# A change to a kernel

A Trainium2 kernel in Tile. Each change is traced through the code before it is run; then its result is given, and at the end why.

## The inputs

From the reference program:

~~~python
D_MODEL = 2048
BATCH = 1
SEQ = 256
DEPTH = 1
HEAD_DIM = 64
N_HEADS_TOTAL = D_MODEL // HEAD_DIM
MIX_WIDTH = N_HEADS_TOTAL * HEAD_DIM
N_NSA_HEADS = N_HEADS_TOTAL // 2
N_FOX_HEADS = N_HEADS_TOTAL - N_NSA_HEADS
NSA_GQA = 4
N_NSA_KV = N_NSA_HEADS // NSA_GQA
CMP_BLOCK = 32
CMP_STRIDE = 16
CMP_HIDDEN = 2 * HEAD_DIM
SLC_BLOCK = 64
SLC_TOP_N = 16
WINDOW = 512
Q_BLOCK = 128
SLC_Q_BLOCK = 64
REL_BUCKETS = 32
REL_MAX_DIST = 128
N_GROUPS = 4
EXPERTS_PER_GROUP = 8
N_EXPERTS = N_GROUPS * EXPERTS_PER_GROUP
EXPERT_TOP_K = 2
EXPERT_FF = D_MODEL // 4
NORM_EPS = 1e-6
NEG_INF = -1e30
FORCE_BONUS = 1e4
NSA_Q_COLS = N_NSA_HEADS * HEAD_DIM
NSA_KV_COLS = N_NSA_KV * HEAD_DIM
NSA_GATE_COLS = N_NSA_HEADS * 3
FOX_COLS = N_FOX_HEADS * HEAD_DIM
IN_SPLIT_SIZES = (NSA_Q_COLS,) + (NSA_KV_COLS,) * 6 + (NSA_GATE_COLS, FOX_COLS, FOX_COLS, FOX_COLS, N_FOX_HEADS)
IN_COLS = sum(IN_SPLIT_SIZES)
kernel_name = 'hybrid_nsa_fox_hmoe'
~~~

The reference program's inputs, by name, type and shape:

~~~text
x: float32 [1, 256, 2048]
attn_norm_w: float32 [1, 2048]
w_in: float32 [1, 2048, 5696]
cmp_pe_k: float32 [1, 32, 64]
cmp_pe_v: float32 [1, 32, 64]
cmp_k_w1: float32 [1, 2048, 128]
cmp_k_w2: float32 [1, 128, 64]
cmp_v_w1: float32 [1, 2048, 128]
cmp_v_w2: float32 [1, 128, 64]
rel_bias_table: float32 [32, 16]
fox_forget_b: float32 [1, 16]
nsa_out_norm_w: float32 [1, 1024]
fox_out_norm_w: float32 [1, 1024]
w_out: float32 [1, 2048, 2048]
ffn_norm_w: float32 [1, 2048]
router_group_w: float32 [1, 2048, 4]
router_group_b: float32 [1, 4]
router_expert_w: float32 [1, 2048, 32]
router_expert_b: float32 [1, 32]
expert_w_gate: float32 [1, 32, 2048, 512]
expert_w_up: float32 [1, 32, 2048, 512]
expert_w_down: float32 [1, 32, 512, 2048]
final_norm_w: float32 [2048]
~~~

## The kernel

This version passes the check below. Parts that the changes do not touch are left out, as marked.

~~~python
import math
from collections import deque
from contextlib import ExitStack
import numpy as np
import concourse.bass as bass
import concourse.tile as tile
from concourse import mybir
from concourse._compat import with_exitstack
F32 = mybir.dt.float32
F32R = mybir.dt.float32r
I32 = mybir.dt.int32
BF16 = mybir.dt.bfloat16
# ... lines 13 to 15 left out
PSUM = bass.MemoryType.PSUM
DRAM = bass.MemoryType.DRAM
P = 128
T = 256
D = 2048
# ... lines 21 to 24 left out
CAP = 64
# ... lines 26 to 37 left out
K_ID, K_IO, K_KEEP = 0, 128, 192
# ... lines 39 to 64 left out
def tile_kernel(ctx: ExitStack, tc: tile.TileContext, a: dict, out):
# ... lines 66 to 69 left out
    big = ctx.enter_context(tc.tile_pool(name="big", bufs=1, reuse_waits="tile"))
# ... lines 71 to 76 left out
    def bank(name, tag="b"):
        if tag == "o":
            return psa.tile([P, 512], F32, tag="o", name=name, bufs=1)
        return (psb if tag == "b" else psa).tile([P, 512], F32, tag=tag, name=name)
# ... lines 81 to 84 left out
    with tc.using_default_side("right"):
        fp = rt_st.enter_context(tc.tile_pool(name="fp", bufs=1))
        wk = rt_st.enter_context(tc.tile_pool(name="wk", bufs=2))
        ap_q = rt_st.enter_context(tc.tile_pool(name="ap_q", bufs=2))
    def m8(tag, name, shape, dt=F32):
        return big.tile([P, *shape], dt, tag=tag, name=name)
    def mm(o, l, r, start, stop):
        pe.matmul(o, l, r, start=start, stop=stop, skip_group_check=True)
    xs = [big.tile([P, D], F32, tag=f"s{t}", name=f"xs{t}") for t in range(2)]
# ... lines 94 to 103 left out
    ident = cst[:, K_ID:K_ID + P]
# ... lines 105 to 126 left out
    def stream_dma(i, part=None):
        if i >= len(items):
            return
        nm, src, _, _, jump = items[i]
        if not part:
            raws[i] = big.tile([P, 4, 512], F32, tag=f"r{i % 3}", name=f"raw_{nm}")
        dst, src = raws[i], src.rearrange("(k p) n -> p k n", p=P)
# ... lines 134 to 140 left out
    def stream_conv(h):
# ... lines 142 to 146 left out
        hi, lo = cv[:, 0], cv[:, 1]
# ... lines 148 to 152 left out
    units = deque()
# ... lines 154 to 181 left out
    def run_items(lo_i, hi_i, after=None):
        for i in range(lo_i, hi_i):
            _, _, chunk, post, _ = items[i]
            stream_dma(i + DMA_AHEAD)
            for kk in range(4):
# ... lines 187 to 189 left out
                hi, lo = halves[h]
                chunk(kk, hi[:, kk % 2, :], lo[:, kk % 2, :])
                background()
            if post is not None:
                post()
            if after is not None:
# ... lines 196 to 201 left out
    oraw = [m8(f"o{i}", f"oraw{i}", (8, T)) for i in range(2)]
# ... lines 203 to 205 left out
    rsb = fp.tile([P, T], F32, name="rsb")
    def square(t, n):
        ns = slice(n * 1024, (n + 1) * 1024)
        act.activation(oraw[0][:, 0:4, :].rearrange("p a b -> p (a b)"), xs[t][:, ns], AF.Square,
                       accum_out=ssx[:, t, n:n + 1])
    def x_rstd():
        dve.tensor_tensor(sx, ssx[:, :, 0], ssx[:, :, 1], ALU.add)
        rstd_of(rsx, sx, D, "vx")
    def x_rows():
        for t in range(2):
            dve.tensor_scalar(oraw[0][:, 4, t * P:(t + 1) * P], ident, rsx[:, t:t + 1], None, ALU.mult)
        yield
        yield
        brs = bank("brs", "s")
        mm(brs[:, :T], onesq, oraw[0][:, 4, :], True, True)
        act.copy(rsb, brs[:, :T])
    vec = cp.tile([P, 64], F32, name="vec")
    pv = bank("pv", "s")
    pe.transpose(pv[:, :64], vec_in[0:64, :], ident[:64, :64])
    act.copy(vec, pv[:, :64])
    w_attn, w_nsa, w_fox, pek, pev = vec[:, 0:16], vec[:, 16:24], vec[:, 24:32], vec[:, 32:48], vec[:, 48:64]
    def x_chunk(k):
        b = bank(f"xt{k}", "s")
        for t in range(2):
            pe.transpose(b[:, t * P:(t + 1) * P], xs[t][:, k * P:(k + 1) * P], ident)
        act.activation(xh(k), b[:, :T], AF.Copy, scale=w_attn[:, k:k + 1])
        dve.scalar_tensor_tensor(xl(k), b[:, :T], w_attn[:, k:k + 1], xh(k).bitcast(F32),
                                 ALU.mult, ALU.subtract)
    def t_mm(ps, col0, k, hi, lo, first):
        st = first and k == 0
        cs = slice(col0, col0 + P)
        mm(ps, hi[:, cs], xh(k), st, False)
        mm(ps, hi[:, cs], xl(k), False, False)
        mm(ps, lo[:, cs], xh(k), False, k == 15)
    def n_mm(ps, t, col0, n, k, hi, lo, first):
        st = first and k == 0
        tk = slice(t * P, (t + 1) * P)
        cs = slice(col0, col0 + n)
        mm(ps, xh(k)[:, tk], hi[:, cs], st, False)
        mm(ps, xh(k)[:, tk], lo[:, cs], False, False)
        mm(ps, xl(k)[:, tk], hi[:, cs], False, k == 15)
    def project(col, kind, name, post, jump=0):
        b = []
        def chunk(kg, kk, hi, lo):
            k = kg * 4 + kk
            if not b:
                b.extend(bank(f"{name}_ps{i}") for i in range(2))
            if kind == "T":
                for ct in range(4):
                    t_mm(b[ct // 2][:, (ct % 2) * T:(ct % 2) * T + T], ct * P, k, hi, lo, ct % 2 == 0)
            else:
                for ct in range(2):
                    t_mm(b[0][:, ct * T:ct * T + T], ct * P, k, hi, lo, ct == 0)
                for t in range(2):
                    n_mm(b[1][:, t * 256:t * 256 + 256], t, 256, 256, k, hi, lo, t == 0)
        for kg in range(4):
            items.append((f"{name}{kg}", w_in[kg * 512:(kg + 1) * 512, col:col + jump + (256 if jump else 512)],
                          lambda kk, hi, lo, kg=kg: chunk(kg, kk, hi, lo),
                          (lambda: post(b)) if kg == 3 else None, jump))
    kc2 = []
    def row_scale(dst, src, f=None, s0=0):
        n, c, w = src.shape
        r = rsb[0:n, s0:s0 + w].unsqueeze(1).broadcast_to([n, c, w])
        if f is None:
            dve.tensor_tensor(dst, src, r, ALU.mult)
# ... lines 271 to 278 stand in the diff
    def evac_kcv(b):
        yield from x_rows()
        yield
        act.activation(w64h, w64, AF.Copy)
        dve.tensor_tensor(w64l, w64, w64h.bitcast(F32), ALU.subtract)
        yield
        for i in range(2):
            kt = kc2[i]
            for gp in range(2):
                src = b[i][64 * gp:64 * gp + 64, :].rearrange("p (c t) -> p c t", c=2)
                row_scale(kt[0:64, gp::2, :], src)
                row_scale(kt[64:128, gp::2, 0:T - 1], src[:, :, 1:T], s0=1)
                yield
    gate = fp.tile([P, 2, 48], F32, name="gate")
    nc_dr = drp.tile([16, T], F32, name="nc_dr")
    rv_dr = drp.tile([16, 384], F32, name="rv_dr")
    fbb = fp.tile([P, 16], F32, name="fbb")
    oh = fp.tile([P, OHW], F32, name="oh")
    tab = fp.tile([P, 64], F32, name="tab")
    pool.memset(tab, 0.0)
    cb = fp.tile([P, 2, 8, 2, 16], F32, name="cb")
    w2 = fp.tile([P, 2, 2, 64], F32, name="w2")
# ... lines 301 to 312 left out
    def w1_loads():
        for i, nm in enumerate("kv"):
            w1 = oraw[i].rearrange("p a b -> p (a b)").rearrange("p (l h) -> p l h", l=16)
            sp.dma_start(w1, a[f"cmp_{nm}_w1"].rearrange("(l q) h -> q l h", q=P))
            w1s.append(w1)
# ... lines 318 to 320 left out
    def gates():
        w1_loads()
        bgt = bank("bgt", "o")
# ... lines 324 to 332 left out
        bg = bank("bg", "o")
        for t in range(2):
            pe.transpose(bg[:, t * 64:t * 64 + 64], gt[:, t * P:(t + 1) * P], ident[:64, :64])
        gf = vec_in.rearrange("p (t c) -> p t c", t=2)
        for t in range(2):
            dve.tensor_scalar(gf[:, t, :], bg[:, t * 64:t * 64 + 64], rsx[:, t:t + 1], None, ALU.mult)
        act.activation(gate, gf[:, :, 0:48], AF.Exp, scale=-1.0)
        z = fp.tile([P, 2, 16], F32, name="z")
        nz = fp.tile([P, 2, 16], F32, name="nz")
        for t in range(2):
            dve.tensor_tensor(z[:, t, :], gf[:, t, 48:64], fbb, ALU.add)
        dve.tensor_scalar(nz, z, -1.0, None, ALU.mult)
        dve.tensor_tensor(z, z, nz, ALU.min)
        act.activation(z, z, AF.Exp)
        act.activation(z, z, AF.Ln, bias=1.0)
        dve.tensor_scalar(gate, gate, 1.0, None, ALU.add)
        dve.reciprocal(gate, gate)
        dve.tensor_scalar(nz, nz, 0.0, None, ALU.max)
        dve.tensor_tensor(nz, nz, z, ALU.add)
        yield
        brv = bank("brv", "s")
        mm(brv[:16, 0:384], tab[0:32, 0:16], oh[0:32, 272 - 127:272 - 127 + 384], True, True)
        rv = gmem[0:16, 1280:1664]
        act.copy(rv[:, P:], brv[:16, P:384])
# ... lines 357 to 360 left out
        bc = bank("bc", "s")
# ... lines 362 to 366 left out
        act.copy(ncs, bc[:16, :T])
# ... lines 368 to 372 left out
        for t in range(2):
            bcb = bank(f"bcb{t}", "s")
# ... lines 375 to 377 left out
            for h in range(2):
                dve.tensor_tensor(cb[:, t, :, h, 0:NBLK],
                                  bcb[:, 0:T].rearrange("p (c r h) -> p h r c", c=16, h=2)[:, h, :, 0:NBLK],
                                  const(K_BM + 16 * t, NBLK).unsqueeze(1).broadcast_to([P, 8, NBLK]),
                                  ALU.add)
            yield
    kcd = fp.tile([P, 4, 2, 16], F32, name="kcd")
    pool.memset(kcd, 0.0)
    vcbd = []
    t_ = m8("m4", "scaled", (2, 4, 256))
    scaled, vcm = t_[:, 0], t_[:, 1].rearrange("p a b -> p (a b)").rearrange("p (g j c) -> p g j c", g=2, j=4)
    def compress():
        bks = []
        bkm = m8("m3", "bk", (2, 16, 64))
        for i, pv_ in enumerate((pek, pev)):
# ... lines 393 to 395 left out
            for g in range(4):
                src = bass.AP(tensor=kc2[i].tensor, offset=kc2[i].offset + g * T,
                              ap=[kc2[i].ap[0], [2, 16], [16, NBLK]])
                pool.tensor_tensor(bkg[:, :, g, 0:NBLK], src, pv_.unsqueeze(2).broadcast_to([P, 16, NBLK]), ALU.add)
            bks.append(bk)
        bh = bank("bhc", "s")
# ... lines 402 to 406 left out
        sg = wk.tile([P, P], F32, tag="pr", name="sg", bufs=4)
        act.activation(sg, bh[:, :P], AF.Exp, scale=-1.0)
        yield
        dve.tensor_scalar(sg, sg, 1.0, None, ALU.add)
        dve.reciprocal(sg, sg)
        dve.tensor_tensor(sg, bh[:, :P], sg, ALU.mult)
        yield
        yield
        bt = bank("bht", "s")
        pe.transpose(bt[:, :P], sg, ident)
        hk = wk.tile([P, 64], F32, tag="pr", name="hk", bufs=4)
        dve.tensor_copy(hk, bt[:, 0:64])
        hv = wk.tile([P, 4, 4, 16], F32, tag="pr", name="hv", bufs=4)
# ... lines 420 to 422 left out
        bkc = bank("bkc", "s")
        mm(bkc[:, :64], w2[:, 0].rearrange("p r d -> p (r d)"), hk, True, True)
        for h in range(2):
            hp = slice(64 * h, 64 * h + 64)
            dve.tensor_copy(kcd[hp, :, h, :], bkc[hp, :64].rearrange("p (g c) -> p g c", g=4))
        vc = vcm
        vcbd.append(vc)
        vmask = const(K_VM, 8).rearrange("p (j h) -> p j h", j=4).unsqueeze(3).broadcast_to([P, 4, 2, 64])
        for G in range(2):
            bvc = bank(f"bvc{G}", "s")
            mm(bvc[:, :P], hv[:, 2 * G:2 * G + 2].rearrange("p g r c -> p (g r c)"),
               w2[:, 1].rearrange("p r d -> p (r d)"), True, True)
            dve.tensor_tensor(vc[:, G].rearrange("p j (h d) -> p j h d", h=2),
                              bvc[:, :P].rearrange("p (h d) -> p h d", h=2).unsqueeze(1).broadcast_to([P, 4, 2, 64]),
                              vmask, ALU.mult)
        yield
    kp, vN = [], {}
    def split_k(tmp, br):
        khi, klo = (k[:, :, br, :] for k in kp)
        for gp in range(2):
            hp, op_ = slice(64 * gp, 64 * gp + 64), slice(64 - 64 * gp, 128 - 64 * gp)
            act.copy(khi[hp, gp::2, :], tmp[hp])
            dve.tensor_tensor(klo[hp, gp::2, :], tmp[hp], khi[hp, gp::2, :].bitcast(F32), ALU.subtract)
            yield
            for k in (khi, klo):
                act.copy(k[op_, gp::2, :], k[hp, gp::2, :].bitcast(F32))
                yield
    def post_kv(b, br):
        if not kp:
            kp.extend(m8(f"m{1 - i}", f"kT{i}", (4, 2, T), F32R) for i in range(2))
        tmp = scaled[:, 0:2, :]
        row_scale(tmp, b[0].rearrange("p (c t) -> p c t", c=2))
        splits.append(split_k(tmp, br))
        vt = fp.tile([P, 2, T], F32, name=f"vN{br}")
        for t in range(2):
# ... lines 458 to 465 stand in the diff
            bias = self.bias()
            st = wk.tile([P, 2, 2], F32, tag="st", name=f"st_{name}", bufs=3)
            sm = wk.tile([P, 2, 2], F32, tag="sm", name=f"sm_{name}", bufs=3)
            sps = [bank(f"s_{name}_{h}", "s") for h in range(2)]
            for t, c0, n in ((1, 0, T), (0, T, P)):
                prods = [self.qk(h, t, slice(0, n)) for h in range(2)]
                np_ = len(prods[0])
                for i in range(np_):
                    for h in range(2):
                        mm(sps[h][:, c0:c0 + n], *prods[h][i], t == 1 and i == 0, i == np_ - 1)
            self.p = []
            parts = ((1, slice(0, T)), (0, slice(T, T + P)))
            for h in range(2):
                pr = wk.tile([P, 384], F32, tag="pr", name=f"pr_{name}_{h}", bufs=4)
                for t, cs in parts:
                    dve.tensor_tensor_reduce(out=pr[:, cs], in0=sps[h][:, cs], in1=bias[h][t], scale=-1.0,
                                             scalar=3.0e38, op0=ALU.add, op1=ALU.min, accum_out=st[:, h, t:t + 1])
                    act.activation(pr[:, cs], pr[:, cs], AF.Exp, bias=st[:, h, t:t + 1], scale=-1.0,
                                   accum_out=sm[:, h, t:t + 1])
                self.p.append(pr)
# ... lines 486 to 583 stand in the diff
        for h in range(2):
            hp, op_ = slice(64 * h, 64 * h + 64), slice(64 - 64 * h, 128 - 64 * h)
            act.copy(qs[hp, j:j + 2, h, :], s_[hp, j:j + 2, :])
            dve.tensor_tensor(qs[op_, j:j + 2, h, :], s_[hp, j:j + 2, :], qs[hp, j:j + 2, h, :].bitcast(F32),
                              ALU.subtract)
    def split_q_later(b, q, qs):
        yield
        split_q(q, qs, 2)
        yield
    pTc = {}
    gb = gate.rearrange("p t (h b) -> p h t b", b=3)
    biases = {}
    def compressed(G, q):
        csc = bank(f"csc{G}", "s")
        for t in range(2):
            for r in range(4):
                o0 = (t * 4 + r) * 32
                mm(csc[:, o0:o0 + 32], q[:, r, t * P:(t + 1) * P],
                   kcd[:, 2 * G + r // 2].rearrange("p h c -> p (h c)"), t == 0 and r == 0, True)
        yield
        scs = wk.tile([P, 16, 16], F32, tag="scs", name=f"scs{G}", bufs=1)
        mx = wk.tile([P, 16], F32, tag="mx", name=f"mx{G}", bufs=1)
        ss = wk.tile([P, 16], F32, tag="ss", name=f"ss{G}", bufs=1)
        pcm = wk.tile([P, 2, P], F32, tag="pcm", name=f"pcm{G}", bufs=1)
        pool.memset(pcm, 0.0)
        scv = scs[:, :, 0:NBLK]
        for t in range(2):
            dve.tensor_tensor(scv[:, 8 * t:8 * t + 8],
                              csc[:, P * t:P * t + P].rearrange("p (u c) -> p u c", c=16)[:, :, 0:NBLK],
                              cb[:, t, 4 * G:4 * G + 4].rearrange("p r h c -> p (r h) c")[:, :, 0:NBLK], ALU.add)
        dve.tensor_reduce(mx, scv, AX.X, ALU.max)
        dve.tensor_scalar(mx, mx, -1e29, None, ALU.max)
        dve.tensor_tensor(scv, scv, mx.unsqueeze(2).broadcast_to([P, 16, NBLK]), ALU.subtract)
        yield
        act.activation(scv, scv, AF.Exp)
        yield
        dve.tensor_reduce(ss, scv, AX.X, ALU.add)
        dve.tensor_scalar(ss, ss, 1e-30, None, ALU.max)
        dve.reciprocal(ss, ss)
        dve.tensor_tensor(ss.rearrange("p (t h) -> p t h", t=2), ss.rearrange("p (t h) -> p t h", t=2),
                          gate.rearrange("p t (h b) -> p t h b", b=3)[:, :, 8 * G:8 * G + 8, 0], ALU.mult)
        dve.tensor_tensor(pcm.rearrange("p t (h c) -> p (t h) c", c=16)[:, :, 0:NBLK], scv,
                          ss.unsqueeze(2).broadcast_to([P, 16, NBLK]), ALU.mult)
        for _ in range(4):
            yield
        bpt = bank(f"bpt{G}", "s")
        for t in range(2):
            pe.transpose(bpt[:, t * P:(t + 1) * P], pcm[:, t], ident)
        pt = fp.tile([P, T], F32, name=f"pTc{G}")
        act.copy(pt, bpt[:, :T])
        pTc[G] = pt
        yield
    def nsa_bias(g):
        if g not in biases:
            bias = ap_q.tile([P, 4, T], F32, tag="m6", name=f"bias{g}", bufs=2)
            act.dma_start(bias, bass.AP(tensor=rv_dr.tensor, offset=rv_dr.offset + 4 * g * 384,
                                        ap=[[1, P], [384, 4], [1, T]]))
            biases[g] = bias
        return biases[g]
    def post_q(b, G):
        q = scaled
        qs = m8(f"m{2 + G}", f"q{G}", (4, 2, T), F32R)
        evac_q(b, q, 0)
        split_q(q, qs, 0)
        evac_q(b, q, 1)
        misc.append(split_q_later(b, q, qs))
        misc.append(compressed(G, q))
        for j in range(4):
            p = 4 * G + j
# ... lines 653 to 666 stand in the diff
            act.dma_start(fb[:, :, 0:2, :].rearrange("p h a b -> p h (a b)"),
                          bass.AP(tensor=nc_dr.tensor, offset=nc_dr.offset + 2 * p * T,
                                  ap=[[0, P], [T, 4], [1, T]]))
            cm = const(K_CM, P).unsqueeze(1).broadcast_to([P, 4, P])
            pool.tensor_tensor(fb[:, :, 2, :], fb[:, :, 0, :], cm, ALU.add)
            pool.tensor_tensor(fb[:, :, 1, :], fb[:, :, 1, :], cm, ALU.add)
            biases["f", p] = fb
        return biases["f", p]
    fx = {}
    def post_fkv(b, G, hf):
        kv = fkv(G, hf)
        row_scale(kv[:, 0:2, :], b[0].rearrange("p (c t) -> p c t", c=2))
        for t in range(2):
            act.activation(kv[:, 2 + t, :], b[1][:, t * 256:t * 256 + 256], AF.Copy, scale=rsx[:, t:t + 1])
        q = fx[G]
        for j in range(2):
            p = 4 * G + 2 * hf + j
            pair = {"i": 8 + p}
            hs = [2 * j, 2 * j + 1]
            def bias_of(p=p, hs=hs, nxt=j == 1):
                fb = fox_bias(p - p % 2)
                if nxt and p < 7:
                    fox_bias(p + 1)
                return [(fb[:, hh, 2, :], fb[:, hh, 0:2, :].rearrange("p a b -> p (a b)")) for hh in hs]
            def qk(h, t, keys, j=j):
                hp = slice(64 * h, 64 * h + 64)
                return [(q[hp, 2 * hf + j, t * P:(t + 1) * P], kv[hp, j, keys])]
# ... lines 694 to 700 stand in the diff
            fmem[tag] = m8(tag, f"fox_{tag}", (2, 4, T))
        return fmem[tag][:, half]
    def post_fq(b, G):
        fx[G] = fox_mem(("m2", "m3")[G], G)
        for i in range(2):
            evac_q(b, fx[G], i)
    def fkv(G, hf):
        return fox_mem(*(("m2", 1), ("m3", 0), ("m1", 0), ("m1", 1))[2 * G + hf])
    project(C_KC, "T", "kcv", post_kcv)
    project(C_KS, "TN", "kvs", lambda b: post_kv(b, 0))
    project(C_KW, "TN", "kvw", lambda b: post_kv(b, 1))
    for G in range(2):
        project(C_Q + 512 * G, "T", f"q{G}", lambda b, G=G: post_q(b, G))
    for G in range(2):
        project(C_FQ + 512 * G, "T", f"fq{G}", lambda b, G=G: post_fq(b, G))
        for hf in range(2):
            c = 512 * G + 256 * hf
            project(C_FK + c, "TN", f"fkv{G}{hf}", lambda b, G=G, hf=hf: post_fkv(b, G, hf), C_FV - C_FK)
# ... lines 719 to 722 left out
    def router_loads():
        sp.dma_start(fw.rearrange("p (j i) -> p j i", j=4), a["ffn_norm_w"].rearrange("(j p i) -> p j i", p=P, i=4))
        for nm, c0, n in (("group", 0, 4), ("expert", 4, 32)):
            st = scaled.rearrange("p a b -> p (a b)")[:, 16 * c0:16 * (c0 + n)].rearrange("p (j i n) -> p j i n", j=4, i=4)
            sp.dma_start(st.rearrange("p j i n -> p j (i n)"),
                         a[f"router_{nm}_w"].rearrange("(j p i) n -> p j (i n)", p=P, i=4))
            pool.tensor_copy(wr[:, :, c0:c0 + n], st.rearrange("p j i n -> p (j i) n"))
            sp.dma_start(rb[:, c0:c0 + n], a[f"router_{nm}_b"].rearrange("(o h) -> o h", o=1).broadcast_to([P, n]))
    def split_o(i):
        wv = (w_nsa, w_fox)[i // 8][:, i % 8:i % 8 + 1]
        act.activation(ob["hi"][i // 8][:, i % 8, :], oraw[i // 8][:, i % 8, :], AF.Copy, scale=wv)
        dve.scalar_tensor_tensor(ob["lo"][i // 8][:, i % 8, :], oraw[i // 8][:, i % 8, :], wv, ob["hi"][i // 8][:, i % 8, :].bitcast(F32),
                                 ALU.mult, ALU.subtract)
        ob["split"] += 1
    def o_split(part):
        for i, nm in enumerate(("hi", "lo")):
            ob.setdefault(nm, []).append(big.tile([P, 8, T], F32R, tag=f"x{2 * i + part}", name=f"o{nm}{part}"))
# ... lines 740 to 742 left out
    def rs_o(part):
        bs = bank(f"bs{part}", "s")
        for t in range(2):
            mm(bs[:, t:t + 1], sq[:, part, t * P:(t + 1) * P], ones, t == 0, True)
        sso = cp.tile([P, 2], F32, name=f"sso{part}")
        dve.tensor_copy(sso, bs[:, 0:2])
        rstd_of(rso[:, 2 * part:2 * part + 2], sso, 1024, f"vo{part}")
    def out_block(part, n):
        b = []
        ns = slice(n * 512, (n + 1) * 512)
        def chunk(kg, kk, hi, lo):
            if not b:
                b.extend(bank(f"wo{part}{n}{t}") for t in range(2))
            k = part * 8 + kg * 4 + kk
            st, en = kg + kk == 0, kg == 1 and kk == 3
            oh_, ol_ = ob["hi"][part], ob["lo"][part]
            ki = k % 8
            for t in range(2):
                tk = slice(t * P, (t + 1) * P)
                mm(b[t], oh_[:, ki, tk], hi, st, False)
                mm(b[t], oh_[:, ki, tk], lo, False, False)
                mm(b[t], ol_[:, ki, tk], hi, False, en)
        def post():
            for t in range(2):
                dve.scalar_tensor_tensor(xs[t][:, ns], b[t], rso[:, 2 * part + t:2 * part + t + 1], xs[t][:, ns],
                                         ALU.mult, ALU.add)
            if part == 1:
                if n == 3:
                    ob["jk"] = big.tile([P, 8, T], F32, tag="c0", name="jk")
                    pool.memset(ob["jk"][:, 4, :], 0.0)
                misc.append(logits(n))
        for kg in range(2):
            r0 = part * 1024 + kg * 512
            items.append((f"wo{part}{n}{kg}", w_out[r0:r0 + 512, ns],
                          lambda kk, hi, lo, kg=kg: chunk(kg, kk, hi, lo), post if kg == 1 else None, 0))
    for part in range(2):
        for n in range(4):
            out_block(part, n)
    hh = []
    def split_h(n, eng):
# ... lines 783 to 792 stand in the diff
            ob["lg"] = bank("blg", "o")
        blg = ob["lg"]
        hT = fs.tile([P, 4, T], F32, tag="hT", name=f"hT{n}")
        if n < 3:
            yield
        for t in range(2):
            jk = (hT if n < 3 else ob["jk"])[:, 2 * t:2 * t + 2, :].rearrange("p i s -> p (i s)")
            act.activation(jk, xs[t][:, ns], AF.Square, accum_out=ssh[:, t, n:n + 1])
        fwb = fw[:, 4 * n:4 * n + 4]
        for t in range(2):
            tk = slice(t * P, (t + 1) * P)
            b = bank(f"bt{n}{t}", "s").rearrange("p (i s) -> p i s", i=4)
            for i in range(4):
                pe.transpose(b[:, i, :], xs[t][:, n * 512 + i:(n + 1) * 512:4], ident)
            m = 2 if t and n == 3 else 4
            dve.tensor_tensor(hT[:, 0:m, tk], b[:, 0:m], fwb[:, 0:m].unsqueeze(2).broadcast_to([P, m, P]), ALU.mult)
            for i in range(m, 4):
                act.activation(hT[:, i, tk], b[:, i], AF.Copy, scale=fwb[:, i:i + 1])
            if n < 3:
                yield
        if n < 3:
            yield
            split_h(n, dve)
            for _ in range(3):
                yield
        for ts in ((slice(0, P), slice(P, T)) if n == 3 else (slice(0, T),)):
# ... lines 819 to 824 left out
    def load_in(nm, w, pr):
        for j in range(4):
            for e in range(2):
                loads.append(((nm, pr, j, e), w[2 * pr + e, j * 512:(j + 1) * 512, :].rearrange("(p i) f -> p (i f)", i=4)))
    load_in("g", w_g, 0)
    for pr in range(16):
        load_in("u", w_u, pr)
        if pr < 15:
            load_in("g", w_g, pr + 1)
            for i in range(4):
                for e in range(2):
                    loads.append((("d", pr, i, e), w_d[2 * pr + e].rearrange("(p i) f -> p i f", i=4)[:, i, :]))
        else:
            for c0, cw in LAST:
                for e in range(2):
                    loads.append((("d", pr, c0, e),
                                  w_d[2 * pr + e].rearrange("(p i) f -> p i f", i=4)[:, :, c0:c0 + cw]))
    loads.append((("fnw",), a["final_norm_w"].rearrange("(o h) -> o h", o=1).broadcast_to([P, D])))
# ... lines 843 to 850 left out
    def expert_load():
# ... lines 852 to 856 left out
        key, src = loads[k]
        t_ = slot(ring_slot(k), [P, D], "_".join(map(str, ("e",) + key)))
        if len(src.shape) == 3:
            t_ = t_[:, :src.shape[1] * src.shape[2]].rearrange("p (i n) -> p i n", i=src.shape[1])
        sp.dma_start(t_, src)
        wt[key] = t_
# ... lines 863 to 875 left out
    for i in range(4):
        _, _, chunk, post, _ = items[i]
        if i:
            stream_dma(i + DMA_AHEAD)
        for kk in range(4):
# ... lines 881 to 900 left out
            hi, lo = halves[h]
# ... lines 902 to 959 left out
    def small(*shape):
        n = math.prod(shape)
        t_ = room[:, left[0]:left[0] + n]
# ... lines 963 to 973 left out
    for lg, c0, c1 in ((lge, 4, 36), (lgg, 0, 4)):
        for t in range(2):
            dve.scalar_tensor_tensor(lg[:, t, :], blg[:, t * 64 + c0:t * 64 + c1], rsh[:, t:t + 1], rb[:, c0:c1],
                                     ALU.mult, ALU.add)
    def first_max(src):
        m, n = src.shape[1:]
        mx, eq, mi = small(m), small(m, n), small(m)
        yield mx, eq
        dve.tensor_reduce(mx, src, AX.X, ALU.max)
        yield
        dve.tensor_tensor(eq, src, mx.unsqueeze(2).broadcast_to([P, m, n]), ALU.is_equal)
        yield
        dve.scalar_tensor_tensor(eq, eq, -1000.0, const(K_I8, n).unsqueeze(1).broadcast_to([P, m, n]),
                                 ALU.mult, ALU.add)
# ... lines 988 to 997 left out
    for _ in range(5):
# ... lines 999 to 1001 left out
    dve.scalar_tensor_tensor(em2, oh1, 3.0 * NEG, el, ALU.mult, ALU.add)
    eg = small(2, 4)
    dve.tensor_tensor(eg, lgg, mg.unsqueeze(2).broadcast_to([P, 2, 4]), ALU.subtract)
    act.activation(eg, eg, AF.Exp)
# ... lines 1006 to 1010 left out
    dve.tensor_tensor(e2, m2, m1, ALU.subtract)
    act.activation(e2, e2, AF.Exp)
    next(s_2)
    dve.tensor_reduce(pg, eg, AX.X, ALU.add)
# ... lines 1015 to 1017 left out
    dve.tensor_scalar(wa, e2, 1.0, None, ALU.add)
# ... lines 1019 to 1023 left out
    dve.tensor_tensor(s12, oh1, oh2, ALU.add)
    dve.tensor_tensor(pairs(sel), s12, ohg8, ALU.mult)
    brk = bank("brk", "s")
# ... lines 1027 to 1032 left out
    dve.tensor_tensor(pgs, ohg, pg.unsqueeze(2).broadcast_to([P, 2, 4]), ALU.mult)
    dve.tensor_tensor(wa, wa, pgs.rearrange("p t g -> p (t g)"), ALU.mult)
    dve.scalar_tensor_tensor(rkm, brk[:, 0:64].rearrange("p (t e) -> p t e", t=2), 1.0, sel, ALU.add, ALU.mult)
    s1 = one_hots(rkm[:, :, 0:4])
    dve.tensor_tensor(wb, wa, e2, ALU.mult)
    dve.tensor_tensor(oh1, oh1, wa.unsqueeze(2).broadcast_to([P, NG, 8]), ALU.mult)
    dve.tensor_tensor(oh2, oh2, wb.unsqueeze(2).broadcast_to([P, NG, 8]), ALU.mult)
    dve.tensor_tensor(pairs(comb), oh1, oh2, ALU.add)
# ... lines 1041 to 1043 left out
    def largest_slot():
        brm = psm.tile([P, 512], F32, tag="A", name="brm")
        dve.tensor_reduce(rm1, rkm, AX.XY, ALU.max)
        pe.transpose(brm[0:1, 0:P], rm1, ident)
        dve.tensor_reduce(rm2, brm[0:1, 0:P], AX.X, ALU.max)
        dve.tensor_copy(rmx, rm2)
    ps_st.close()
    fs_st.close()
    mp = ctx.enter_context(tc.tile_pool(name="mp", bufs=2, reuse_waits="tile"))
    psm = ctx.enter_context(tc.tile_pool(name="psm", bufs=2, space=PSUM, reuse_waits="tile"))
    ring["ready"] = NS
    used(0)
    rc = mp.tile([P, 2, 32, 2], F32, tag="rc", name="rc", bufs=1)
    rsb2 = rsh.unsqueeze(2).broadcast_to([P, 2, 32])
    dve.tensor_tensor(rc[:, :, :, 0], comb, rsb2, ALU.mult)
    dve.tensor_copy(rc[:, :, :, 1], rsb2)
    def gather_j(nm_, xg, s1, j, n):
        xt_ = mp.tile([P, 4, 4 * CAP], F32, tag="xg", name=f"xg{nm_}{j}", bufs=4)
        xg.append(xt_)
        m = n * CAP
        per = 512 // m
        for i0 in range(0, 4, per):
            bx = psm.tile([P, 512], F32, tag="A", name=f"bx{nm_}{j}{i0}")
# ... lines 1067 to 1073 stand in the diff
    def flip(nm_, s1, h, rc_):
        bt = psm.tile([P, 512], F32, tag="A", name=f"bsc{nm_}")
        for t in range(2):
            pe.transpose(bt[:, t * P:(t + 1) * P], s1[:, t, 2 * h:2 * h + 2].rearrange("p e c -> p (e c)").bitcast(F32),
                         ident)
        for e in range(2):
            for t in range(2):
                mm(bt[CAP * e:CAP * e + CAP, T:T + 2], s1[:, t, 2 * h + e].bitcast(F32), rc_[:, t, e, :], t == 0, t == 1)
        scT = mp.tile([P, T], F32R, tag="scT", name=f"scT{nm_}", bufs=3)
        act.copy(scT, bt[:, :T])
        c2 = mp.tile([P, 2], F32, tag="c2", name=f"c2{nm_}", bufs=3)
        act.copy(c2, bt[:, T:T + 2])
        return scT, c2
    def half_in(nm_, nm, xg, h, w, done=None, b=None, js=range(4), between=None):
        if b is None:
            b = psm.tile([P, 512], F32, tag="GU", name=f"b{nm}{nm_}")
        for j in js:
            for i in range(4):
                for e in range(2):
                    hs = slice(CAP * e, CAP * e + CAP)
                    mm(b[hs, :], xg[j][:, i, P * h + CAP * e:P * h + CAP * e + CAP], w(j, e)[:, i * 512:(i + 1) * 512],
                       j + i == 0, j == 3 and i == 3)
            if done is not None:
                done()
            if between is not None:
# ... lines 1099 to 1101 left out
    def gated(bg_, c2):
        if not hids:
            hids.append(slot(TEMP[0], [P, 4, 512], "hids"))
        hids.append(hids[0][:, len(hids) % 2])
        act.activation(hids[-1], bg_, AF.Silu, scale=c2[:, 1:2])
        return hids[-1]
    def times(hg, bu_, c2):
        dve.scalar_tensor_tensor(hg, bu_, c2[:, 0:1], hg, ALU.mult, ALU.mult)
    def hidden_t(nm_, hg, k):
        bh = psm.tile([P, 512], F32, tag="A", name=f"bh{nm_}")
        for i in range(4):
            pe.transpose(bh[:, i * P:(i + 1) * P], hg[:, i:512:4], ident)
        hT = hids[0][:, 2 + k].rearrange("p (i s) -> p i s", i=4)
        act.copy(hT, bh.rearrange("p (i s) -> p i s", i=4))
        return hT
    def down(nm_, hT, w, done=None):
        by = [psm.tile([P, 512], F32, tag="Y", name=f"by{nm_}{n}", bufs=4) for n in range(4)]
        for i in range(4):
            for n in range(4):
                for e in range(2):
                    hs = slice(CAP * e, CAP * e + CAP)
                    mm(by[n][hs, :], hT[:, i, hs], w(i, e)[:, n * 512:(n + 1) * 512], i == 0, i == 3)
            if done is not None:
                done()
        if not ys:
            ys.append(slot(TEMP[3], [P, 2, 2, 512], "ys", F32R))
            y.extend(slot(TEMP[1 + t], [P, D], f"y{t}") for t in range(2))
        return by
    def split_y(by, n):
        hi, lo = ys[0][:, n % 2, 0], ys[0][:, n % 2, 1]
        act.copy(hi, by[n])
        dve.tensor_tensor(lo, by[n], hi.bitcast(F32), ALU.subtract)
    def scatter_n(nm_, scT, n, base):
        ns = slice(n * 512, (n + 1) * 512)
        for t in range(2):
            bo = psm.tile([P, 512], F32, tag="A", name=f"bo{nm_}{n}{t}")
# ... lines 1138 to 1145 stand in the diff
    def down_cols(nm_, hT, w, c):
        if not yc:
            yc.append(slot(TEMP[3], [P, D], "yc"))
        c0, cw = c
        by = psm.tile([P, 512], F32, tag="Y", name=f"by{nm_}{c0}", bufs=4)
        for i in range(4):
            for e in range(2):
                hs = slice(CAP * e, CAP * e + CAP)
                mm(by[hs, :cw], hT[:, i, hs], w(c0, e)[:, i, :], i == 0, i == 3)
        act.copy(yc[0][:, c0:c0 + cw], by[:, :cw])
    def scatter_cols(nm_, scT, c):
        c0, cw = c
        for t in range(2):
            bo = psm.tile([P, 512], F32, tag="A", name=f"bo{nm_}{c0}{t}")
            mm(bo[:, :cw], scT[:, t * P:(t + 1) * P].bitcast(F32), yc[0][:, c0:c0 + cw], True, True)
            dve.tensor_tensor(y[t][:, c0:c0 + cw], y[t][:, c0:c0 + cw], bo[:, :cw], ALU.add)
    def pair_rc(pr):
        return rc[:, :, 2 * pr:2 * pr + 2, :]
    xg = []
# ... lines 1165 to 1173 left out
    for pr in range(16):
# ... lines 1175 to 1177 left out
        more = h == 1 and pr < 15
# ... lines 1179 to 1181 left out
        def in_u(j):
            if by is not None and j in (0, 2):
# ... lines 1184 to 1196 left out
        def in_g(j):
            if j == 0:
                got.append(hidden_t(nm_, hg, h))
# ... lines 1200 to 1210 left out
    def final(nm_, cols, fnw, o, begin, end):
# ... lines 1212 to 1216 left out
        for ci, c in enumerate(cols):
            for _ in range(2 if ci == 2 else 1):
                if ci < n - 1:
                    begin(next(ahead))
            if ci == n - 2:
                dve.tensor_reduce(sy, ssy[:, :, 0:ci], AX.X, ALU.add)
                dve.tensor_scalar(sy, sy, 1.0 / D, EPS, ALU.mult, ALU.add)
            end(c)
            ns = slice(c[0], c[0] + c[1])
            last = ci == n - 1
            for t in range(2):
                jk = hids[0][:, t, :c[1]]
                if last and t:
                    dve.scalar_tensor_tensor(jk, y[t][:, ns], 1.0, y[t][:, ns], ALU.mult, ALU.mult,
                                             accum_out=ssy[:, t, ci:ci + 1])
                else:
                    act.activation(jk, y[t][:, ns], AF.Square, accum_out=ssy[:, t, ci:ci + 1])
            if last:
# ... lines 1235 to 1239 left out
        for n in range(4):
            ns = slice(n * 512, (n + 1) * 512)
# ... lines 1242 to 1250 left out
    with tc.If(over >= CAP + 1):
        for r in range(1, T // CAP):
            with tc.For_i(0, 32, 2) as e0:
# ... lines 1254 to 1264 left out
                def dyn(w, j, e, down_=False):
                    t_ = slot(next(turn), [P, D], f"dyn{nm_}{j}{e}")
                    if down_:
                        src = w[bass.ds(e0 + e, 1)].rearrange("o (p i) f -> p i (o f)", i=4)[:, j, :]
                    else:
                        src = w[bass.ds(e0 + e, 1), j * 512:(j + 1) * 512, :].rearrange("o (p i) f -> p (o i f)", i=4)
# ... lines 1271 to 1320 left out
~~~

## The check

Each version is built for the chip and then run in the instruction-level simulator with its race detector on. The run must end, and the outputs must be finite and agree with the reference within bounds. A version can fail by a data race, a semaphore race, a deadlock, NaN or inf, wrong values, a read of memory that it has not written, or a refusal by the build. The simulator fills memory that was never written with NaN and refuses most reads of bytes that still belong to an earlier tile. Tile gives a tile its slot at its first write; tiles of one tag take their slots in the order in which the code first writes them, while other ready work may be reordered; a deadlock over slots is found when the kernel is built. The race detector takes semaphore waits and drains, with what follows from them, as order. Queue order serves between TensorE's matmuls and transposes, except in the row-tile case below; on another engine it does not order a compute instruction's write after an earlier compute instruction's read, whatever the distance. It also counts as data races, when nothing orders them, two engines on one PSUM bank and 32-partition quadrant, reads included; two matmuls from different row tiles of one tiling mode into one bank and quadrant; and two Pool instructions in which different Q7 cores both read or both write the same 16 partitions, the cores being counted from each operand's start partition. A wait on an engine's compute instruction covers its earlier compute instructions. Most reads of SBUF or PSUM bytes last written under another tensor's name are refused, padding included.

## Change 1, to the kernel above

~~~diff
--- before.py
+++ after.py
@@ -271,8 +271,7 @@
         else:
             dve.scalar_tensor_tensor(dst, src, f, r, ALU.mult, ALU.mult)
     def post_kcv(b):
-        t_ = fp.tile([P, 2, 4, T], F32, name="kc2")
-        kc2.extend(t_[:, i] for i in range(2))
+        kc2.extend(ap_q.tile([P, 4, T], F32, tag="m6", name=f"kc2{i}", bufs=2) for i in range(2))
         misc.append(evac_kcv(b))
         misc.append(gates())
         misc.append(compress())
@@ -458,8 +457,20 @@
             act.activation(vt[:, t, :], b[1][:, t * 256:t * 256 + 256], AF.Copy, scale=rsx[:, t:t + 1])
         vN[br] = vt
     sq = fp.tile([P, 2, T], F32, name="sq")
+    def pair_end(i, oT):
+        if i < 8:
+            G, j = divmod(i, 4)
+            mm(oT[:, :T], vcbd[0][:, G, j, :], pTc[G], False, True)
+        act.copy(oraw[i // 8][:, i % 8, :], oT[:, :T])
+        part = i // 8
+        if i % 8 == 0:
+            pool.tensor_tensor(sq[:, part, :], oraw[i // 8][:, i % 8, :], oraw[i // 8][:, i % 8, :], ALU.mult)
+        else:
+            s2 = wk.tile([P, T], F32, tag="pcm", name=f"s2_{i}", bufs=1)
+            pool.tensor_tensor(s2, oraw[i // 8][:, i % 8, :], oraw[i // 8][:, i % 8, :], ALU.mult)
+            pool.tensor_tensor(sq[:, part, :], sq[:, part, :], s2, ALU.add)
     class Unit:
-        def __init__(self, name, qk, bias, v, gmul, first, last, pair):
+        def __init__(self, name, qk, bias, v, pair):
             self.__dict__.update(locals())
         def a(self):
             name = self.name
@@ -486,98 +497,83 @@
             for h in range(2):
                 dve.tensor_scalar(sm[:, h], sm[:, h], 1e-30, None, ALU.max)
                 dve.reciprocal(sm[:, h], sm[:, h])
-                if self.gmul is not None:
-                    dve.tensor_tensor(sm[:, h], sm[:, h], self.gmul[:, h], ALU.mult)
                 for t, cs in parts:
                     dve.tensor_scalar(self.p[h][:, cs], self.p[h][:, cs], sm[:, h, t:t + 1], None, ALU.mult)
         def b(self):
-            self.t = []
+            self.t = wk.tile([P, 2, 384], F32, tag="pT", name=f"pT_{self.name}")
             for h in range(2):
                 pr = self.p[h]
                 tp = bank(f"t_{self.name}_{h}", "s")
                 pe.transpose(tp[:, P:2 * P], pr[:, 0:P], ident)
                 pe.transpose(tp[:, 2 * P:3 * P], pr[:, P:2 * P], ident)
                 pe.transpose(tp[:, 0:P], pr[:, 2 * P:3 * P], ident)
-                pT = wk.tile([P, 384], F32, tag="pT", name=f"pT_{self.name}_{h}", bufs=6)
-                (act.copy if h else dve.tensor_copy)(pT, tp[:, 0:384])
-                self.t.append(pT)
+                (act.copy if h else dve.tensor_copy)(self.t[:, h], tp[:, 0:384])
         def c(self):
-            pr = self.pair
-            if self.first:
-                pr["o"] = bank(f"o{pr['i']}", "o")
-            oT = pr["o"]
-            hp = [slice(0, 64), slice(64, 128)]
-            nsa = pr["i"] < 8
+            i = self.pair["i"]
+            oT = bank(f"o{i}", "o")
             for h in range(2):
-                mm(oT[hp[h], 0:T], self.v[h][0], self.t[h][:, 0:T], self.first, False)
+                mm(oT[64 * h:64 * h + 64, 0:T], self.v[h][0], self.t[:, h, 0:T], True, False)
             for h in range(2):
-                mm(oT[hp[h], P:T], self.v[h][1], self.t[h][:, T:T + P], False, self.last and not nsa)
-            if self.last:
-                self.done(oT)
-        def done(self, oT):
-            i = self.pair["i"]
-            if i < 8:
-                G, j = divmod(i, 4)
-                mm(oT[:, :T], vcbd[0][:, G, j, :], pTc[G], False, True)
-            act.copy(oraw[i // 8][:, i % 8, :], oT[:, :T])
-            part = i // 8
-            if i % 8 == 0:
-                pool.tensor_tensor(sq[:, part, :], oraw[i // 8][:, i % 8, :], oraw[i // 8][:, i % 8, :], ALU.mult)
-            else:
-                s2 = wk.tile([P, T], F32, tag="pcm", name=f"s2_{i}", bufs=1)
-                pool.tensor_tensor(s2, oraw[i // 8][:, i % 8, :], oraw[i // 8][:, i % 8, :], ALU.mult)
-                pool.tensor_tensor(sq[:, part, :], sq[:, part, :], s2, ALU.add)
-    class Head(Unit):
-        def __init__(self, name, h, q, g, bias, gmul, pair):
+                mm(oT[64 * h:64 * h + 64, P:T], self.v[h][1], self.t[:, h, T:T + P], False, True)
+            pair_end(i, oT)
+    class Tile:
+        def __init__(self, name, t, q, g, bias, gmul, pair):
             self.__dict__.update(locals())
         def a(self):
-            name, h, g = self.name, self.h, self.g
-            hp = slice(64 * h, 64 * h + 64)
+            name, t, g = self.name, self.t, self.g
             bias = self.bias()
+            n = P + t * P
             st = wk.tile([P, 2, 2], F32, tag="st", name=f"st_{name}", bufs=3)
             sm = wk.tile([P, 2, 2], F32, tag="sm", name=f"sm_{name}", bufs=3)
-            sps = {t: bank(f"s_{name}_{t}", "s") for t in (1, 0)}
+            b = [bank(f"s_{name}_{i}", "s") for i in range(1 + t)]
+            sps = [b[t * h][:, (1 - t) * T * h:(1 - t) * T * h + 2 * n] for h in range(2)]
             for i in range(2):
-                for t in (1, 0):
-                    n = P + t * P
-                    o = sps[t][:, 0:2 * n].rearrange("p (b k) -> p b k", b=2)
-                    q = self.q[:, h, t * P:(t + 1) * P]
-                    if i == 0:
-                        mm(o, q, kp[0][:, g, :, 0:n], True, False)
-                    else:
-                        mm(o, q[hp], kp[1][hp, g, :, 0:n], False, True)
-            self.p = [wk.tile([P, 384], F32, tag="pr", name=f"pr_{name}_{b}", bufs=4) for b in range(2)]
-            for t, cs in ((1, slice(0, T)), (0, slice(T, T + P))):
-                n = P + t * P
-                for b in range(2):
-                    pr = self.p[b]
-                    dve.tensor_tensor_reduce(out=pr[:, cs], in0=sps[t][:, b * n:(b + 1) * n], in1=bias[t], scale=-1.0,
-                                             scalar=3.0e38, op0=ALU.add, op1=ALU.min, accum_out=st[:, b, t:t + 1])
-                    act.activation(pr[:, cs], pr[:, cs], AF.Exp, bias=st[:, b, t:t + 1], scale=-1.0,
-                                   accum_out=sm[:, b, t:t + 1])
+                for h in range(2):
+                    hp = slice(64 * h, 64 * h + 64) if i else slice(0, P)
+                    mm(sps[h].rearrange("p (b k) -> p b k", b=2), self.q[hp, h, t * P:(t + 1) * P],
+                       kp[i][hp, g, :, 0:n], i == 0 and (t == 1 or h == 0), i == 1)
+            self.p = [wk.tile([P, 2, n], F32, tag="pr", name=f"pr_{name}_{h}", bufs=4) for h in range(2)]
+            for h in range(2):
+                pr = self.p[h]
+                for r in range(2):
+                    dve.tensor_tensor_reduce(out=pr[:, r], in0=sps[h][:, r * n:(r + 1) * n], in1=bias[h], scale=-1.0,
+                                             scalar=3.0e38, op0=ALU.add, op1=ALU.min, accum_out=st[:, h, r:r + 1])
+                    act.activation(pr[:, r], pr[:, r], AF.Exp, bias=st[:, h, r:r + 1], scale=-1.0,
+                                   accum_out=sm[:, h, r:r + 1])
             dve.tensor_scalar(sm, sm, 1e-30, None, ALU.max)
             dve.reciprocal(sm, sm)
             dve.tensor_tensor(sm, sm, self.gmul, ALU.mult)
-            for t, cs in ((1, slice(0, T)), (0, slice(T, T + P))):
-                for b in range(2):
-                    dve.tensor_scalar(self.p[b][:, cs], self.p[b][:, cs], sm[:, b, t:t + 1], None, ALU.mult)
+            for h in range(2):
+                for r in range(2):
+                    dve.tensor_scalar(self.p[h][:, r], self.p[h][:, r], sm[:, h, r:r + 1], None, ALU.mult)
         def b(self):
-            super().b()
-            self.pair[self.h] = self.t
+            t, pr = self.t, self.pair
+            if t:
+                pr["pT"] = wk.tile([P, 2, 2, 384], F32, tag="pT", name=f"pT_{self.name}")
+                for h in range(2):
+                    tp = bank(f"t_{self.name}_{h}", "s")
+                    for r in range(2):
+                        for k in range(2):
+                            pe.transpose(tp[:, T * r + P * k:T * r + P * k + P], self.p[h][:, r, k * P:(k + 1) * P], ident)
+                    (act.copy if h else dve.tensor_copy)(pr["pT"][:, h, :, P:], tp.rearrange("p (r k) -> p r k", r=2))
+            else:
+                tp = bank(f"t_{self.name}", "s")
+                for h in range(2):
+                    for r in range(2):
+                        pe.transpose(tp[:, T * h + P * r:T * h + P * r + P], self.p[h][:, r], ident)
+                act.copy(pr["pT"][:, :, :, 0:P], tp.rearrange("p (h r k) -> p h r k", h=2, r=2))
         def c(self):
-            if self.h == 0:
+            if self.t:
                 return
-            pr = self.pair
-            i, g = pr["i"], self.g
-            oT = bank(f"o{i}", "o")
-            hp = [slice(0, 64), slice(64, 128)]
+            pT, g = self.pair["pT"], self.g
+            oT = bank(f"o{self.pair['i']}", "o")
             for b in range(2):
                 v = [vN[b][:, t, 64 * g:64 * g + 64] for t in range(2)]
                 for h in range(2):
-                    mm(oT[hp[h], 0:T], v[0], pr[h][b][:, 0:T], b == 0, False)
+                    mm(oT[64 * h:64 * h + 64, 0:T], v[0], pT[:, h, b, 0:T], b == 0, False)
                 for h in range(2):
-                    mm(oT[hp[h], P:T], v[1], pr[h][b][:, T:T + P], False, False)
-            self.done(oT)
+                    mm(oT[64 * h:64 * h + 64, P:T], v[1], pT[:, h, b, T:T + P], False, False)
+            pair_end(self.pair["i"], oT)
     def evac_q(b, q, i):
         row_scale(q[:, 2 * i:2 * i + 2, :], b[i].rearrange("p (c t) -> p c t", c=2), 0.125)
     def split_q(s_, qs, j):
@@ -653,14 +649,14 @@
             g = p // 2
             pair = {"i": p}
             hs = [2 * (j % 2), 2 * (j % 2) + 1]
-            for h in range(2):
-                def bias_of(g=g, hh=hs[h], nxt=j % 2 == 1):
+            for t in (1, 0):
+                def bias_of(t=t, g=g, hs=hs, nxt=j % 2 == 1):
                     bi = nsa_bias(g)
                     if nxt:
                         nsa_bias(g + 1) if g < 3 else fox_bias(0)
-                    return bi[:, hh, P - 1::-1], bi[:, hh, T - 1::-1]
-                units.append(Head(f"n{p}{h}", h, qs[:, j], g, bias_of,
-                                  gate.rearrange("p t (h b) -> p h b t", b=3)[:, 2 * p + h, 1:3, :], pair))
+                    return [bi[:, hh, t * P + P - 1::-1] for hh in hs]
+                units.append(Tile(f"n{p}{t}", t, qs[:, j], g, bias_of,
+                                  gate.rearrange("p t (h b) -> p t h b", b=3)[:, t, 2 * p:2 * p + 2, 1:3], pair))
     def fox_bias(p):
         if ("f", p) not in biases:
             fb = ap_q.tile([P, 4, 3, P], F32, tag="m6", name=f"fb{p}", bufs=2)
@@ -694,7 +690,7 @@
             units.append(Unit(f"f{p}", qk, bias_of,
                               [[kv[:, 2 + t, 64 * (2 * j + h):64 * (2 * j + h) + 64] for t in range(2)]
                                for h in range(2)],
-                              None, True, True, pair))
+                              pair))
     fmem = {}
     def fox_mem(tag, half):
         if tag not in fmem:
@@ -783,10 +779,12 @@
         if not hh:
             hh.extend([m8(tag, f"hh{t}{k}", (D,), F32R) for k, tag in enumerate(HH[t])] for t in range(2))
         ns = slice(n * 512, (n + 1) * 512)
-        for t in range(2):
-            act.copy(hh[t][0][:, ns], xs[t][:, ns])
-        for t in range(2):
-            eng.tensor_tensor(hh[t][1][:, ns], xs[t][:, ns], hh[t][0][:, ns].bitcast(F32), ALU.subtract)
+        src = [xs[t][:, ns].rearrange("p (q i) -> p i q", i=4) for t in range(2)]
+        for t in range(2):
+            act.copy(hh[t][0][:, ns].rearrange("p (i q) -> p i q", i=4), src[t])
+        for t in range(2):
+            eng.tensor_tensor(hh[t][1][:, ns].rearrange("p (i q) -> p i q", i=4), src[t],
+                              hh[t][0][:, ns].bitcast(F32).rearrange("p (i q) -> p i q", i=4), ALU.subtract)
     def logits(n):
         ns = slice(n * 512, (n + 1) * 512)
         if n == 0:
@@ -1067,7 +1065,7 @@
             for t in range(2):
                 for k in range(2):
                     for i in range(i0, i0 + per):
-                        mm(bx[:, (i - i0) * m:(i - i0 + 1) * m], hh[t][k][:, j * 512 + i:(j + 1) * 512:4],
+                        mm(bx[:, (i - i0) * m:(i - i0 + 1) * m], hh[t][k][:, j * 512 + i * P:j * 512 + (i + 1) * P],
                            s1[:, t, 0:n].rearrange("p e c -> p (e c)"), i == i0 and t + k == 0, t + k == 2)
             dve.tensor_tensor(xt_[:, i0:i0 + per, 0:m], bx.rearrange("p (i s) -> p i s", i=per),
                               fw[:, 4 * j + i0:4 * j + i0 + per].unsqueeze(2).broadcast_to([P, per, m]), ALU.mult)
@@ -1138,8 +1136,10 @@
             for k in range(2):
                 mm(bo, scT[:, t * P:(t + 1) * P], ys[0][:, n % 2, k], k == 0, k == 1)
             if base is None:
-                dve.tensor_tensor(y[t][:, ns], hh[t][0][:, ns].bitcast(F32), bo, ALU.add)
-                pool.tensor_tensor(y[t][:, ns], y[t][:, ns], hh[t][1][:, ns].bitcast(F32), ALU.add)
+                hi, lo = (hh[t][k][:, ns].bitcast(F32).rearrange("p (i q) -> p i q", i=4) for k in range(2))
+                yp = y[t][:, ns].rearrange("p (q i) -> p i q", i=4)
+                dve.tensor_tensor(yp, hi, bo.rearrange("p (q i) -> p i q", i=4), ALU.add)
+                pool.tensor_tensor(yp, yp, lo, ALU.add)
             else:
                 dve.tensor_tensor(y[t][:, ns], base[t][:, ns], bo, ALU.add)
     yc = []
~~~

### Trace

1. The diff, hunk by hunk.
- `post_kcv`: `kc2` leaves one `fp` tile and becomes two `[P, 4, T]` tiles in `ap_q`, tag `m6`, `bufs=2`, shared with `bias{g}` and `fb{p}`.
- `pair_end` takes the body of `Unit.done`; `Unit` loses `gmul`, `first`, `last`.
- `Unit.b`: one `pT` tile `[P, 2, 384]`, pool default `bufs=2` in place of 6.
- `Head` (one unit per head) becomes `Tile` (one per query tile): new `s` bank layout, `pr` `[P, 2, n]`, `pT` `[P, 2, 2, 384]`.
- `post_q`: units for `t in (1, 0)`, new bias slices and gate view.
- `post_fkv`: shorter argument list.
- `split_h`, `gather_j`, `scatter_n`: `hh` columns stored as `(i q)` inside each 512 block.

2. Tag `m6`, two slots. Can `kc2` and the biases deadlock? `evac_kcv` writes `kc20`, then `kc21`: slots A and B. Their printed reader is `pool.tensor_tensor(bkg[...], src, ...)` in `compress`. On the printed lines, `bias0` is first written in the `a()` of unit `n01`, which needs `post_q`, three projections later. It waits for the release of `kc20`, and `compress` takes no input from a bias tile. After that the tag cycles `bias0`, `bias1`, and so on as before. The drain of `misc` in `background()` is left out; all three generators are queued at the first projection. No cycle on the printed lines.

3. The hand-built pattern on `kc2[i]`: `ap=[kc2[i].ap[0], [2, 16], [16, NBLK]]`, offset `g * T`. Tensor, offset and partition step come from the new tile, row 1024 elements. The upper half is written only for `0:T - 1`. With NBLK taken as (256 − 32)/16 + 1 = 15 (its definition is left out), the highest column is 2·15 + 16·14 = 254. Column 255 stays unread, and g = 3 reaches 768 + 254 = 1022, inside the row.

4. SBUF. `kc2` frees 8 KiB in `fp` and fits the `m6` slot of `fb`, 4·3·128·4 = 6144 B. `pr` grows from 1536 B to 2048 B, times 4: +2048 B. `pT` goes from 6 × 1536 = 9216 B to 2 × 6144 = 12288 B: +3072 B. Net: 3072 B less.

5. Score banks in `Tile.a`. For t = 1: n = 256, `sps[h] = b[h][:, 0:512]`, start on i = 0 for both heads, each in its own bank. For t = 0: n = 128, one bank, h = 0 at columns 0:256, h = 1 at 256:512, each read as 2 × 128. Start is set only for i = 0, h = 0. The Trainium skill, page "PSUM — Partial Sum Buffer", states that a first matmul clears the written-bits of the whole bank on the quadrants it writes, and that a later group on disjoint columns finds its bits clear and overwrites. So h = 1, i = 0 overwrites 256:512 and both i = 1 matmuls add. The sums are right.

6. Do the neighbours on TensorE in that loop share a row tile? The line is `hp = slice(64 * h, 64 * h + 64) if i else slice(0, P)`. The four matmuls for t = 0, all into `b[0]`, output partitions 0–127:
- i = 0, h = 0: operands on partitions 0–127, columns 0:256.
- i = 0, h = 1: partitions 0–127, columns 256:512.
- i = 1, h = 0: `self.q[0:64]`, `kp[1][0:64]`, columns 0:256.
- i = 1, h = 1: `self.q[64:128]`, `kp[1][64:128]`, columns 256:512.
The Trainium skill, page "TensorE: Matmul & The Clock Gate", states that the row position of a tile comes from the partition where the operands start. The third and fourth matmuls are therefore 64-row matmuls at row 0 and row 64: two row tiles of one tiling mode, back to back, into one bank and all four quadrants.

7. Does anything order them? No wait, drain or read by another engine stands between the two in the code. Neither reads the other's output. Tile gives two TensorE writes queue order only, and the check excludes queue order across row tiles. Disjoint columns do not help, since the check counts by bank and quadrant. The old `Head` used one `hp` for both its banks, so a bank met one 64-row tile only; `Unit.a` keeps `sps[h]` per head; t = 1 here has `b[h]` per head. Only t = 0 puts both heads in `b[0]`. The pair is a data race, first at `n00`, again at `n10` through `n70`.

8. Bias. Old: `bias[0] = bi[:, hh, P - 1::-1]`, `bias[1] = bi[:, hh, T - 1::-1]`. New start `t * P + P - 1` gives 127 for t = 0 and 255 for t = 1, lengths 128 and 256, equal to n. The list runs over `hs`, indexed by h. They match.

9. Gate. The view `p t h b` at `[:, t, 2p:2p+2, 1:3]` has shape `[P, 2, 2]` as (head, branch); `sm[:, h, r]` has the same order. All four entries of `st` and `sm` are written by `accum_out` before `tensor_scalar(sm, sm, ...)`.

10. `pT` layout. For t = 1 the transposes fill `tp` at 256r + 128k, 0 to 512, copied to `pT[:, h, r, 128:384]`: key block 0 at 128:256, key block 1 at 256:384. For t = 0 they fill 256h + 128r, copied to `pT[:, h, r, 0:128]`. `c()` reads `0:T` (key block 0, query tiles 0 and 1) with `v[0]` and `T:T + P` with `v[1]` into `oT[.., P:T]`, the old layout. The t = 1 unit comes first, so `pr["pT"]` exists for t = 0. Each `tp` is read by one engine only.

11. `pT` slots. One tile per pair, two slots: pairs 0, 1 take both, pair 2 waits on `c()` of `n00`. The a/b/c spacing is in lines left out. The old six slots held four tiles per pair, one and a half pairs; the new two hold two pairs, or two fox units against three before. A slot deadlock cannot be shown from the printed lines.

12. `oT` groups. The two heads write partitions 0–63 and 64–127 with full 128-row operands, each starting at b = 0; separate quadrants, independent bits. `pair_end` adds the compressed branch over `:T` for i < 8, as `done` did.

13. `hh` permutation. Stored column i·128 + q holds `xs` column 4q + i. `gather_j` reads `j*512 + i*P` onward, which gives columns i, i + 4, …, the old `i::4` slice. `scatter_n` views `y` and `bo` as `(q i) -> i q` and `hi`, `lo` as `(i q)`; element (i, q) agrees on all four. The DVE add has one PSUM input; the Pool add touches SBUF only, from partition 0. Other readers of `hh` in left-out lines are not visible.

14. Weighing. Space, operands, written-bits and index maps close. The slot question of step 11 is open but unshown. The fault of steps 6 and 7 lies in fixed code on every schedule and is met at the first t = 0 unit, before any `hh` code. The forecast is a race report on the two i = 1 matmuls into `b[0]`.

Verdict before the run: it fails with a data race (chance of passing: 6 in 100).

### Result

The version failed with a data race.

~~~text
PsumBankConflict: PSUM bank conflict (core 0): PE WRITE(s_n00_0_1511) and the earlier PE WRITE(s_n00_0_1511) both use PSUM bank 5, partitions 0-31, and nothing orders them: the earlier instruction is PE instruction #987 and engine PE is only synchronized with PE instructions through #927. PSUM collision: two Tensor Engine matmuls from different row tiles (stationary operands at SBUF partitions 0 and 64, tiling mode 64x128) write the same PSUM bank quadrant (partitions 0-127 and 0-127) without ordering. The PE array runs different row tiles of one tiling mode concurrently; on trn2 this is NRT error 1004 (PSUM_COLLISION) at 4 or more fp32 columns per matmul and silently wrong sums at 1-2 columns.
Prior Instruction I-1514 :  PE Matmult out=[dt.float32@s_n00_0_1511_set:[[512, 128], [1, 256]]] in=[dt.float32r@kT1_814_set:[[2048, 64], [256, 2], [1, 128]], dt.float32r@q0_1379_set:[[2048, 64], [1, 128]]] start_tensor_calc=False stop_tensor_calc=True tile_size=(64, 128) tile_position=(0, 0) 
Current Instruction I-1515 :  PE Matmult out=[dt.float32@s_n00_0_1511_set+256:[[512, 128], [1, 256]]] in=[dt.float32r@kT1_814_set+131072:[[2048, 64], [256, 2], [1, 128]], dt.float32r@q0_1379_set+131328:[[2048, 64], [1, 128]]] start_tensor_calc=False stop_tensor_calc=True tile_size=(64, 128) tile_position=(64, 0)  update:S[PE_49]+=16
~~~

## Trying a fix

Steps 6 and 7 found it: I-1514 and I-1515 are the i = 1 matmuls of `n00`, t = 0, at tile positions (0, 0) and (64, 0), both into `s_n00_0_1511`. A repair must give each head its own bank and its own start.

~~~diff
--- before.py
+++ after.py
@@ -526,11 +526,10 @@
             st = wk.tile([P, 2, 2], F32, tag="st", name=f"st_{name}", bufs=3)
             sm = wk.tile([P, 2, 2], F32, tag="sm", name=f"sm_{name}", bufs=3)
-            b = [bank(f"s_{name}_{i}", "s") for i in range(1 + t)]
-            sps = [b[t * h][:, (1 - t) * T * h:(1 - t) * T * h + 2 * n] for h in range(2)]
+            sps = [bank(f"s_{name}_{h}", "s")[:, 0:2 * n] for h in range(2)]
             for i in range(2):
                 for h in range(2):
                     hp = slice(64 * h, 64 * h + 64) if i else slice(0, P)
                     mm(sps[h].rearrange("p (b k) -> p b k", b=2), self.q[hp, h, t * P:(t + 1) * P],
-                       kp[i][hp, g, :, 0:n], i == 0 and (t == 1 or h == 0), i == 1)
+                       kp[i][hp, g, :, 0:n], i == 0, i == 1)
             self.p = [wk.tile([P, 2, n], F32, tag="pr", name=f"pr_{name}_{h}", bufs=4) for h in range(2)]
             for h in range(2):
~~~

Head 0 meets only the 64-row tile at 0 and head 1, of the two 64-row tiles, only the one at 64, each in its own bank, with a start that clears stale bits there. The t = 0 unit now takes two `s` banks, as t = 1 and `Unit.a` do, so no larger simultaneous need arises. Remaining risks are the `pT` and `m6` slots and left-out readers of the permuted `hh`; the build already passed, which makes a slot deadlock unlikely. Chance of passing: 86 in 100.

The patched version passed the check.

The run confirms that one bank per head removes the race and that no second fault shows in the simulator; the patched version was not run on a chip. The patch cures the fault: no score tile of a unit now meets both 64-row tiles, and the code names no wait between them. A bank per head is one repair and not the only one, as the try has it: a wait between the two matmuls would also order them. It gives up the single shared bank for t = 0, a part of the change. The other hunks passed together, so none is proven alone. No other printed place needs mending.

## Why change 1 failed

The rule that decides is the check's: two matmuls from different row tiles of one tiling mode may not write one bank and quadrant unordered. The Trainium skill, page "PSUM — Partial Sum Buffer", gives the same rule for the chip. Before the change, one `hp` per `Head` unit kept the second row tile out of its banks. A chip would be harmed (not run): error 1004 from 4 fp32 columns per matmul; these write 256.

The trace in hindsight. The forecast was right, and steps 6 and 7 decided it. Step 2 (drain of `misc`), step 3 (NBLK taken as 15), step 11 (a/b/c spacing) and step 13 (other readers of `hh`) rested on left-out lines. The failing version was built and reached the simulator, so no slot deadlock arose on `m6` or `pT`. The patched version keeps those tags, the `kc2` pattern and the `hh` permutation and passes, which settles these doubts for the simulator. The trace named no second fault, and none showed.

To carry over. When a change packs two matmul outputs into one PSUM bank, list the operand start partition and row count of each matmul into that bank. Where two row tiles of one tiling mode would write the same quadrant of that bank, they need separate banks or quadrants, or a wait or an explicit drain between them, even on disjoint columns with correct start flags.
